# A change to a kernel

A Trainium2 kernel in Tile for eight cores. Each change is traced through the code before it is run; then its result is given, and at the end why.

## The inputs

From the reference program:

~~~python
D_MODEL = 1024
BATCH = 1
SEQ = 512
DEPTH = 1
HEAD_DIM = 64
MIX_WIDTH = D_MODEL
N_GROUPS = 4
GROUP_WIDTH = MIX_WIDTH // N_GROUPS
HEADS_PER_GROUP = GROUP_WIDTH // HEAD_DIM
FOX_HEADS = HEADS_PER_GROUP
MOBA_HEADS = HEADS_PER_GROUP
SB_HEADS = HEADS_PER_GROUP
SWA_HEADS = HEADS_PER_GROUP
SWA_KV_HEADS = SWA_HEADS // 2
SWA_KV_WIDTH = SWA_KV_HEADS * HEAD_DIM
QUERY_BLOCK = 128
MOBA_BLOCK = 256
MOBA_TOPK = 3
MOBA_QUERY_CHUNK = 32
SWA_WINDOW = 128
NUM_BUCKETS = 32
REL_MAX_DISTANCE = 1024
RMS_EPS = 1e-6
FORGET_BIAS_INIT = 2.0
NEG_INF = -1e30
ATTN_SCALE = HEAD_DIM ** -0.5
SPLIT_SIZES = (
    GROUP_WIDTH, GROUP_WIDTH, GROUP_WIDTH, FOX_HEADS, GROUP_WIDTH,
    GROUP_WIDTH, GROUP_WIDTH, GROUP_WIDTH, GROUP_WIDTH,
    GROUP_WIDTH, GROUP_WIDTH, GROUP_WIDTH, GROUP_WIDTH,
    GROUP_WIDTH, SWA_KV_WIDTH, SWA_KV_WIDTH, GROUP_WIDTH,
)
IN_WIDTH = sum(SPLIT_SIZES)
kernel_name = 'hybrid_fox_moba_stickbreak_swa_block'
_drawn_inputs = setup_float32
def setup_float32(seed: int = 0) -> dict:
    key = jax.random.key(0)
    ks = jax.random.split(key, 10)
    x = jax.random.normal(ks[0], (BATCH, SEQ, D_MODEL), jnp.float32)
    norm_gain = 1.0 + 0.02 * jax.random.normal(ks[1], (DEPTH, D_MODEL), jnp.float32)
    w_in = jax.random.normal(ks[2], (DEPTH, D_MODEL, IN_WIDTH), jnp.float32) * D_MODEL ** -0.5
    b_forget = FORGET_BIAS_INIT + 0.1 * jax.random.normal(ks[3], (DEPTH, FOX_HEADS), jnp.float32)
    fox_qk_gain = 1.0 + 0.02 * jax.random.normal(ks[4], (DEPTH, 2, HEAD_DIM), jnp.float32)
    moba_qk_gain = 1.0 + 0.02 * jax.random.normal(ks[5], (DEPTH, 2, HEAD_DIM), jnp.float32)
    swa_qk_gain = 1.0 + 0.02 * jax.random.normal(ks[6], (DEPTH, 2, HEAD_DIM), jnp.float32)
    sinks = 0.5 * jax.random.normal(ks[7], (DEPTH, SWA_HEADS), jnp.float32)
    w_out = jax.random.normal(ks[8], (DEPTH, MIX_WIDTH, D_MODEL), jnp.float32) * MIX_WIDTH ** -0.5
    rel_bias = 0.1 * jax.random.normal(ks[9], (NUM_BUCKETS, MOBA_HEADS + SWA_HEADS), jnp.float32)
    return {'x': x, 'norm_gain': norm_gain, 'w_in': w_in, 'b_forget': b_forget,
            'fox_qk_gain': fox_qk_gain, 'moba_qk_gain': moba_qk_gain, 'swa_qk_gain': swa_qk_gain,
            'sinks': sinks, 'w_out': w_out, 'rel_bias': rel_bias}
def setup_float32(seed=0):
    import zlib
    import numpy as np
    out = dict(_drawn_inputs(seed))
    spreads = {}
    factors = {'norm_gain': 6.858,
     'b_forget': 6.71,
     'fox_qk_gain': 8.0,
     'moba_qk_gain': 8.0,
     'swa_qk_gain': 8.0,
     'sinks': 8.0,
     'rel_bias': 8.0}
    for name, (base, spread) in spreads.items():
        noise = np.random.default_rng([zlib.crc32(name.encode()), seed]).standard_normal(out[name].shape)
        drawn = base * np.exp(spread * noise) if base else spread * noise
        out[name] = __import__('jax').numpy.asarray(drawn.astype(out[name].dtype))
    for name, factor in factors.items():
        out[name] = (out[name] * factor).astype(out[name].dtype)
    return out
def setup_inputs():
    return {k: jnp.asarray(v).astype(jnp.bfloat16) for k, v in setup_float32(0).items()}
~~~

## The kernel

This version passes the check below. Lines that stand in the diff are not repeated here, as marked.

~~~python
import math
import numpy as np
import ml_dtypes
from concourse import mybir, bass
from concourse.libnrt import PhysicalAddress, get_dma_mask_from_physical, logical_to_physical_core_id
from concourse.kernels.custom_comms.operand import DstId, remote_transfer
BF = mybir.dt.bfloat16
F16 = mybir.dt.float16
F32 = mybir.dt.float32
AF = mybir.ActivationFunctionType
OP = mybir.AluOpType
AX = mybir.AxisListType
NEG = -1e30
EPS = 1e-6
def input_shard_spec():
    return {}
def rel_bucket(dist):
    d = np.maximum(dist, 0)
    ratio = np.log(np.maximum(d, 1).astype(np.float32) / np.float32(16)) / np.float32(math.log(64.0))
    large = np.minimum(16 + (ratio * np.float32(16)).astype(np.int32), 31)
    return np.where(d < 16, d, large)
def masks(me, dests, per):
    taken, out = 0, {}
    for pd in sorted(dests, key=lambda d: bin(get_dma_mask_from_physical(me, d)).count("1")):
        free = get_dma_mask_from_physical(me, pd) & ~taken
        mine = [e for e in range(16) if free >> e & 1][:per]
        assert len(mine) == per
        out[pd] = sum(1 << e for e in mine)
        taken |= out[pd]
    return out
def consts():
    p = np.arange(128)[:, None]
    f = np.arange(128)[None, :]
    ident = (p == f).astype(np.float32)
    anti = (p + f == 127).astype(np.float32)
    causal = np.where(f > p, NEG, 0.0)
# ... lines 37 to 50 stand in the diff
    PE, ACT, DVE, POOL, SP = nc.tensor, nc.scalar, nc.vector, nc.gpsimd, nc.sync
    x, W, wout, out = ins["x"], ins["w_in"], ins["w_out"], outs[0]
    GROUPS = [list(range(8))]
    cb_np, oh_np = consts()
    cb_d = nc.inline_tensor(cb_np, name="cb_const")
    oh_d = nc.inline_tensor(oh_np, name="oh_const")
    nc_all = [mybir.EngineType.PE, mybir.EngineType.Activation, mybir.EngineType.DVE, mybir.EngineType.Pool, mybir.EngineType.SP]
# ... lines 58 to 67 stand in the diff
        ow = [T([128, 256], BF, f"o{w}") for w in range(2)]
        def arms():
            for arm in tc.SwitchCoreId([mybir.EngineType.Pool], n=128):
                rank = arm.logical % 8
                ph = [logical_to_physical_core_id(arm.logical - rank + r, arm.node_id_4, trn_type="TRN2") for r in range(8)]
                yield arm.pa.phys, rank, ph
        def send(pd, m, sem, src, dst):
            pa = PhysicalAddress.from_phys(pd)
            return remote_transfer(dst_ids=[DstId(rid=pa.rid, pnc=pa.pnc)], dma_engine_mask=m, remote_sem=sem, src=src, dst=dst)
        with tc.manual_schedule(), tc.collective(replica_groups=GROUPS, shared_outs=[t[:] for t in ya + oa], sems=4) as cc:
            cb = T([128, 5, 128], BF, "cb")
            cbv = cb_d[:, :].rearrange("p (a b) -> p a b", a=5)
            xt = T([128, 4, 1024], BF, "xt")
            for t in range(4):
# ... lines 82 to 97 stand in the diff
            onesb = T([128, 128], BF, "onesb")
            for z in (meanm, meanq, meank):
                DVE.memset(z[:], 0.0)
            DVE.memset(meanm[0:64, 0:64], 1.0 / 64)
            DVE.memset(meanm[64:128, 64:128], 1.0 / 64)
# ... lines 103 to 128 stand in the diff
            kvfix = ty * (h - (h >> 1)) * 64
            seg = {
                ("q", 0): o1 + ty * 2052, ("q", 1): o1 + ty * (3076 - 1028) + 1028,
                ("k", 0): o1 + ty * 2052 + 256, ("k", 1): o1 + ty * (3332 - 1284) + 1284 - kvfix,
                ("v", 0): o1 + ty * 2052 + 512, ("v", 1): o1 + ty * (3460 - 1540) + 1540 - kvfix,
                ("g", 0): o1 + ty * (2820 - 772) + 772, ("g", 1): o1 + ty * (3588 - 1796) + 1796,
            }
            bf_ = T([128, 1], BF, "bfcol")
            sk_ = T([128, 1], BF, "skcol")
            for n in "qkvg":
                for j in range(2):
                    off = nc.s_assert_within(seg[(n, j)], 0, 3844 - 64, skip_runtime_bounds_check_because="column offset of a head")
                    SP.dma_start(out=wr[n][:, :, 64 * j:64 * j + 64], in_=Wv[:, :, bass.ds(off, 64)])
                if n == "v":
                    SP.dma_start(out=wr["v"][:, :, 128:129], in_=Wv[:, :, bass.ds(h + 768, 1)])
# ... lines 144 to 161 stand in the diff
            id16 = T([128, 128], F16, "id16")
            DVE.tensor_copy(id16[:], ident)
            for t in range(4):
                tp = PS(f"tp{t}", BF)
# ... lines 166 to 181 stand in the diff
            ACT.activation(lns[:], ss[:], AF.Ln, scale=1.0 / 1024, bias=epsc[:])
# ... lines 183 to 189 stand in the diff
            def wfold(n):
                cols = 129 if n == "v" else 128
                w16[n] = T([128, 8, cols], F16, "w16" + n)
                for j in range(2):
                    sl = slice(64 * j, 64 * j + 64)
                    DVE.tensor_tensor(w16[n][:, :, sl], wr[n][:, :, sl], gb[:], op=OP.mult)
                if n == "v":
                    DVE.tensor_tensor(w16[n][:, :, 128:129], wr[n][:, :, 128:129], gn[:].unsqueeze(2), op=OP.mult)
# ... lines 198 to 241 stand in the diff
            up32 = T([128, 128], F32, "up32")
            POOL.tensor_copy(up32[:], upper)
            uf = T([128, 4], F32, "uf")
# ... lines 245 to 262 stand in the diff
                def s0(self):
# ... lines 264 to 277 stand in the diff
                    self.pt = PS("pt" + self.tag)
# ... lines 279 to 294 stand in the diff
                    PE.matmul(po[:, sl], lhsT=a, rhs=b, start=n == 0, stop=n == len(ops) - 1)
            def ymul(po, i):
# ... lines 297 to 339 stand in the diff
                    DVE.tensor_scalar(uf[:, t:t + 1], vp[:, 256 * (t % 2) + 128:256 * (t % 2) + 129], rr[:, t:t + 1], bf32[:],
                                      op0=OP.mult, op1=OP.add)
                au = T([128, 4], F32, "au")
                ACT.activation(au[:], uf[:], AF.Abs)
                ACT.activation(au[:], au[:], AF.Exp, scale=-1.0)
# ... lines 345 to 366 stand in the diff
                    DVE.scalar_tensor_tensor(r3, neg, -1.0, cpad[:, :, 0:1], op0=OP.mult, op1=OP.subtract)
                    DVE.tensor_copy(cpad[:, :, 1:2], r3)
                    DVE.tensor_tensor(cpad[:, :, 2:3], r3, cpad[:, :, 1:2], op=OP.subtract)
                def crows():
                    cr = PS("cr", BF)
# ... lines 372 to 388 stand in the diff
                    PE.matmul(sc[:, S - 128:S], lhsT=ident, rhs=causal, start=False, stop=False)
                    PE.matmul(sc[:, 0:S], lhsT=qf[:, S - 128:S], rhs=kz[0][:, 0:S], start=False, stop=True)
                def mk_unit(j, i):
                    S = 128 * i + 128
# ... lines 393 to 431 stand in the diff
                    return bass.AP(tensor=a.tensor, offset=a.offset + n - 1, ap=[ap[0], [-1, n]])
# ... lines 433 to 506 stand in the diff
                for c in range(8):
                    for q in range(4):
                        PE.matmul(op_[32 * q:32 * q + 32, 0:256], lhsT=ya[w][:, c, :], rhs=wo[:, c, 256 * q:256 * q + 256],
                                  start=c == 0, stop=c == 7)
                DVE.tensor_tensor(ow[w][:], op_[:, 0:256], xr[w][:], op=OP.add)
                for me, rank, ph in arms():
                    m = get_dma_mask_from_physical(me, ph[0])
                    m = sum(1 << e for e in [e for e in range(16) if m >> e & 1][:8])
                    cc.remote_dma_fused([send(ph[0], m, cc.sems[2 + w].sem, ow[w][:], oa[w][:, rank, :])])
                    if rank == 0:
                        cc.wait_inc(cc.sems[2 + w], 64, acquire=[oa[w][:]])
        with tc.If(pall == 0):
            for w in (1, 0):
                ov = out[0, 256 * w:256 * w + 256, :].rearrange("(r t) (q j) -> q t r j", r=8, q=4)
                for q in range(4):
                    (SP if q % 2 else ACT).dma_start(out=ov[q], in_=oa[w][32 * q:32 * q + 32])
~~~

## The check

Each version is built for the chip and then run in the instruction-level simulator with its race detector on. The run must end, and the outputs must be finite and agree with the reference within bounds. A version can fail by a data race, a semaphore race, a deadlock, NaN or inf, wrong values, a read of memory that it has not written, or a refusal by the build. The simulator fills memory that was never written with NaN and refuses most reads of bytes that still belong to an earlier tile. Tile gives a tile its slot at its first write; tiles of one tag take their slots in the order in which the code first writes them, while other ready work may be reordered; a deadlock over slots is found when the kernel is built.

## Change 1, to the kernel above

~~~diff
--- before.py
+++ after.py
@@ -37,14 +37,12 @@
     strict = np.where(f >= p, NEG, 0.0)
     upper = (p <= f).astype(np.float32)
     cb = np.concatenate([ident, anti, causal, strict, upper], 1).astype(ml_dtypes.bfloat16)
-    oh = np.zeros((64, 1024), np.float32)
+    oh = np.zeros((64, 2, 640), np.float32)
     for w in range(640):
         d = 511 - w
-        oh[rel_bucket(np.array(d)) if d >= 0 else 32, w] = 1.0 if d >= 0 else NEG
-    for w in range(384):
-        d = 255 - w
+        oh[rel_bucket(np.array(d)) if d >= 0 else 32, 0, w] = 1.0 if d >= 0 else NEG
         ok = 0 <= d < 128
-        oh[rel_bucket(np.array(d)) if ok else 32, 640 + w] = 1.0 if ok else NEG
+        oh[rel_bucket(np.array(d)) if ok else 32, 1, w] = 1.0 if ok else NEG
     return cb, oh.astype(ml_dtypes.bfloat16)
 def kernel(tc, ins, outs):
     nc = tc.nc
@@ -58,10 +56,16 @@
     with tc.sbuf_pool(name="sb", bufs=1) as sb, tc.psum_pool(name="ps", bufs=1) as pp:
         def T(shape, dt, name):
             return sb.tile(shape, dt, name=name)
-        def PS(name, dt=F32, shape=None):
-            return pp.tile(shape or [128, 512 if dt == F32 else 1024], dt, name=name, tag="ps", bufs=7)
-        def PO(name):
-            return pp.tile([128, 512], F32, name=name, tag="po", bufs=1)
+        banks = [pp.tile([128, 512], F32, name=f"bank{i}") for i in range(8)]
+        rot = {"list": [3, 4, 5, 6], "n": 0}
+        def PS(name, dt=F32, bank=None):
+            if bank is None:
+                bank = rot["list"][rot["n"] % len(rot["list"])]
+                rot["n"] += 1
+            ap = banks[bank][:]
+            return ap if dt == F32 else ap.bitcast(dt)
+        def rotate(*order):
+            rot["list"], rot["n"] = list(order), 0
         yw = [T([128, 256], BF, f"y{w}") for w in range(2)]
         ya = [T([128, 8, 32], BF, f"ya{w}") for w in range(2)]
         oa = [T([128, 8, 256], BF, f"oa{w}") for w in range(2)]
@@ -82,16 +86,24 @@
                 (SP if t % 2 == 0 else ACT).dma_start(out=xt[:, t, :], in_=x[0, 128 * t:128 * t + 128, :])
                 if t == 0:
                     ACT.dma_start(out=cb[:, 0, :], in_=cbv[:, 0, :])
-            pall = nc.partition_id()
             gn = T([128, 8], BF, "gn")
-            oh = T([64, 1024], BF, "oh")
+            oh = T([64, 640], BF, "oh")
             relx = T([64, 128], BF, "relx")
             gt = T([128, 128], BF, "gt")
             warm = T([128, 512], BF, "warm")
             DVE.memset(warm[:], 0.0)
+            wp = PS("wp")
+            for _ in range(6):
+                PE.matmul(wp[:], lhsT=warm[:, 0:128], rhs=warm[:], start=True, stop=True)
+            POOL.dma_start(out=gn[:], in_=ins["norm_gain"][0].rearrange("(p k) -> p k", p=128))
             DVE.memset(relx[:], 0.0)
             DVE.memset(relx[32:64, :], 1.0)
             DVE.memset(gt[:], 1.0)
+            ACT.preload_act_table_set("natural_log_exp_and_others")
+            pall = nc.partition_id()
+            ty = pall >> 2
+            h = pall & 3
+            ty1 = nc.s_assert_within(ty, 0, 1, skip_runtime_bounds_check_because="core index is below 8")
             meanm = T([128, 128], BF, "meanm")
             meanq = T([128, 128], BF, "meanq")
             meank = T([128, 128], BF, "meank")
@@ -103,26 +115,28 @@
             DVE.memset(meanq[64:128, 0:64], 1.0 / 64)
             DVE.memset(meank[64:128, 64:128], 1.0 / 64)
             DVE.memset(onesb[:], 1.0)
+            ones16 = T([128, 128], F16, "ones16")
+            DVE.memset(ones16[:], 1.0)
             ones32 = T([128, 128], F32, "ones32")
             DVE.memset(ones32[:], 1.0)
             epsc = T([128, 1], F32, "epsc")
             DVE.memset(epsc[:], EPS)
-            POOL.dma_start(out=gn[:], in_=ins["norm_gain"][0].rearrange("(p k) -> p k", p=128))
             POOL.dma_start(out=relx[0:32, 0:1], in_=ins["rel_bias"][:, bass.ds(pall, 1)])
-            POOL.dma_start(out=oh[:], in_=oh_d[:, :])
+            POOL.dma_start(out=oh[:], in_=oh_d[:, :, :].rearrange("k a b -> k (a b)")[:, bass.ds(ty1 * 640, 640)])
             POOL.dma_start(out=gt[0:2, 0:64], in_=ins["fox_qk_gain"][0])
             POOL.dma_start(out=gt[0:2, 64:128], in_=ins["moba_qk_gain"][0])
             POOL.dma_start(out=gt[2:4, 64:128], in_=ins["swa_qk_gain"][0])
             vz = [T([128, 4, 128], F16, f"vz{j}") for j in range(2)]
             kz = [T([128, 512], F16, f"kz{j}") for j in range(2)]
             cpad = T([128, 4, 128], BF, "cpad")
+            qs = T([128, 512], F16, "qs")
+            qw = T([128, 512], F16, "qw")
             gb = T([128, 8, 64], BF, "gb")
             POOL.tensor_copy(gb[:], gn[:].unsqueeze(2).to_broadcast([128, 8, 64]))
             for z in (*vz, *kz, cpad):
                 POOL.memset(z[:], 0.0)
-            ACT.preload_act_table_set("natural_log_exp_and_others")
-            ty = pall >> 2
-            h = pall & 3
+            POOL.memset(qs[64:128, :], 0.0)
+            POOL.memset(qw[0:64, :], 0.0)
             Wv = W[0].rearrange("(p k) e -> p k e", p=128)
             wr = {n: T([128, 8, 129 if n == "v" else 128], BF, "wr" + n) for n in "qkvg"}
             o1 = h * 64
@@ -144,18 +158,11 @@
                     SP.dma_start(out=bf_[:], in_=ins["b_forget"][0:1, bass.ds(h, 1)].to_broadcast([128, 1]))
                     SP.dma_start(out=sk_[:], in_=ins["sinks"][0:1, bass.ds(h, 1)].to_broadcast([128, 1]))
             SP.dma_start(out=cb[:, 1:5, :], in_=cbv[:, 1:5, :])
+            ext = T([1, 640], BF, "ext")
+            BT = T([128, 512], BF, "BT")
             wo = T([128, 8, 1024], BF, "wo")
-            for a in range(4):
-                SP.dma_start(out=wo[64 * (a % 2):64 * (a % 2) + 64, 4 * (a // 2):4 * (a // 2) + 4, :],
-                             in_=wout[0, 256 * a:256 * a + 256, :].rearrange("(c p) e -> p c e", p=64))
             xr = [T([128, 256], BF, f"xr{w}") for w in range(2)]
-            for w in range(2):
-                for q in range(4):
-                    SP.dma_start(out=xr[w][32 * q:32 * q + 32, :], in_=x[0, bass.ds(pall * 32 + 256 * w, 32), 256 * q:256 * q + 256])
             ident, anti, causal, strict, upper = (cb[:, a, :] for a in range(5))
-            wp = PS("wp")
-            for _ in range(8):
-                PE.matmul(wp[:], lhsT=warm[:, 0:128], rhs=warm[:], start=True, stop=True)
             xT = T([128, 8, 512], BF, "xT")
             ss = T([128, 4], F32, "ss")
             junk = T([128, 1024], BF, "junk")
@@ -166,16 +173,7 @@
                 xv = xt[:, t, :].rearrange("p (d k) -> p k d", k=8)
                 for k in range(8):
                     PE.transpose(tp[:, 128 * k:128 * k + 128], xv[:, k, :], ident)
-                tv = tp[:].rearrange("p (k t) -> p k t", k=8)
-                sl = slice(128 * t, 128 * t + 128)
-                if t < 3:
-                    DVE.tensor_copy(xT[:, :, sl], tv)
-                else:
-                    DVE.tensor_copy(xT[:, 0:5, sl], tv[:, 0:5, :])
-                    ACT.copy(xT[:, 5:8, sl], tv[:, 5:8, :])
-                if t < 2:
-                    ACT.activation(junk[:], xt[:, t, :], AF.Square, accum_out=ss[:, t:t + 1])
-            for t in range(2, 4):
+                DVE.tensor_copy(xT[:, :, 128 * t:128 * t + 128], tp[:].rearrange("p (k t) -> p k t", k=8))
                 ACT.activation(junk[:], xt[:, t, :], AF.Square, accum_out=ss[:, t:t + 1])
             lns = T([128, 4], F32, "lns")
             rr = T([128, 4], F32, "rr")
@@ -183,7 +181,7 @@
             ACT.activation(rr[:], lns[:], AF.Exp, scale=-0.5)
             bt0, bt1 = PS("bt0"), PS("bt1")
             PE.matmul(bt0[:], lhsT=relx[:], rhs=oh[:, 0:512], start=True, stop=True)
-            PE.matmul(bt1[:], lhsT=relx[:], rhs=oh[:, 512:1024], start=True, stop=True)
+            PE.matmul(bt1[:, 0:128], lhsT=relx[:], rhs=oh[:, 512:640], start=True, stop=True)
             gtp = PS("gtp", BF)
             PE.transpose(gtp[:, 0:128], gt[:], ident)
             w16 = {}
@@ -198,44 +196,47 @@
             def projT(n, ks=range(8)):
                 for k in ks:
                     PE.matmul(pj[n][:], lhsT=w16[n][:, k, :], rhs=xT[:, k, :], start=k == 0, stop=k == 7)
-            pj = {"q": PS("pjq")}
+            pj = {"q": PS("pjq", bank=0)}
             qp = pj["q"]
             wfold("q")
             projT("q")
-            ext = T([1, 1024], BF, "ext")
             gc = T([128, 4], F32, "gc")
             DVE.tensor_copy(ext[:, 0:512], bt0[0:1, :])
-            DVE.tensor_copy(ext[:, 512:1024], bt1[0:1, :])
+            DVE.tensor_copy(ext[:, 512:640], bt1[0:1, 0:128])
             DVE.tensor_copy(gc[:], gtp[:, 0:4])
-            BT = T([128, 512], BF, "BT")
-            src = ext[0:1, bass.ds(nc.s_assert_within(ty * 384, 0, 384, skip_runtime_bounds_check_because="ty is 0 or 1"), 512)]
-            ap = [list(q) for q in src.ap]
-            src = bass.AP(tensor=src.tensor, offset=src.offset, ap=[ap[0], [1, 128], [1, 512]])
-            POOL.dma_start(out=BT[:], in_=src)
+            src = ext[0:1, 0:512]
+            src = bass.AP(tensor=src.tensor, offset=src.offset, ap=[list(src.ap[0]), [1, 128], [1, 512]])
+            SP.dma_start(out=BT[:], in_=src)
+            for a in range(4):
+                SP.dma_start(out=wo[64 * (a % 2):64 * (a % 2) + 64, 4 * (a // 2):4 * (a // 2) + 4, :],
+                             in_=wout[0, 256 * a:256 * a + 256, :].rearrange("(c p) e -> p c e", p=64))
+            for w in range(2):
+                for q in range(4):
+                    SP.dma_start(out=xr[w][32 * q:32 * q + 32, :], in_=x[0, bass.ds(pall * 32 + 256 * w, 32), 256 * q:256 * q + 256])
             DVE.tensor_scalar(gc[:, 1:2], gc[:, 1:2], 0.125, None, op0=OP.mult)
             DVE.tensor_scalar(gc[:, 3:4], gc[:, 3:4], 0.125, None, op0=OP.mult)
             sq = T([128, 512], BF, "sqq")
             ACT.activation(sq[:], qp[:], AF.Square)
+            wfold("k")
+            pj["k"] = kp = PS("pjk", bank=1)
+            projT("k", range(6))
+            sk2 = T([128, 512], BF, "sqk")
             ep = T([128, 4], F32, "ep")
+            r64 = T([128, 4], F32, "r64")
             DVE.tensor_scalar(ep[:], ss[:], EPS / 1024, EPS * EPS, op0=OP.mult, op1=OP.add)
-            wfold("k")
-            pj["k"] = kp = PS("pjk")
-            projT("k")
-            sk2 = T([128, 512], BF, "sqk")
+            DVE.tensor_scalar(r64[:], rr[:], 64.0, None, op0=OP.mult)
             de = T([128, 4, 128], BF, "de")
-            dh = T([128, 4, 128], BF, "dh")
-            dl = T([128, 4, 128], BF, "dl")
+            dh = T([128, 4, 128], F16, "dh")
+            for t in range(4):
+                DVE.tensor_scalar(dh[:, t, :], ident, r64[:, t:t + 1], None, op0=OP.mult)
             for t in range(4):
                 DVE.tensor_scalar(de[:, t, :], ident, ep[:, t:t + 1], None, op0=OP.mult)
-            for t in range(4):
-                DVE.tensor_scalar(dh[:, t, :], ident, rr[:, t:t + 1], None, op0=OP.mult)
-                DVE.scalar_tensor_tensor(dl[:, t, :], ident, rr[:, t:t + 1], dh[:, t, :], op0=OP.mult, op1=OP.subtract)
             wfold("v")
             rp = PS("rp")
-            PE.matmul(rp[:], lhsT=onesb[:], rhs=dh[:].rearrange("p a b -> p (a b)"), start=True, stop=False)
-            PE.matmul(rp[:], lhsT=onesb[:], rhs=dl[:].rearrange("p a b -> p (a b)"), start=False, stop=True)
+            PE.matmul(rp[:], lhsT=ones16[:], rhs=dh[:].rearrange("p a b -> p (a b)"), start=True, stop=True)
+            projT("k", range(6, 8))
             rT = T([128, 512], F32, "rT")
-            ACT.copy(rT[:], rp[:])
+            ACT.activation(rT[:], rp[:], AF.Copy, scale=1.0 / 64)
             ACT.activation(sk2[:], kp[:], AF.Square)
             bf32 = T([128, 1], F32, "bf32")
             POOL.tensor_copy(bf32[:], bf_[:])
@@ -245,18 +246,16 @@
             gate = T([128, 512], F32, "gate")
             gg = T([128, 512], F32, "gg")
             qf = T([128, 512], F16, "qf")
+            cl = T([128, 512], F32, "cl")
             def2 = de[:].rearrange("p a b -> p (a b)")
             def proj_v(t, vp):
                 o = vp[:, 256 * (t % 2):256 * (t % 2) + 129]
                 for k in range(8):
                     PE.matmul(o, lhsT=xT[:, k, 128 * t:128 * t + 128], rhs=w16["v"][:, k, :], start=k == 0, stop=k == 7)
-            def evac_v(t, vp, eng=None):
+            def evac_v(t, vp):
                 for j in range(2):
                     src = vp[:, 256 * (t % 2) + 64 * j:256 * (t % 2) + 64 * j + 64]
-                    if eng is ACT:
-                        ACT.activation(vz[j][:, t, 64 * j:64 * j + 64], src, AF.Copy, scale=rr[:, t:t + 1])
-                    else:
-                        DVE.tensor_scalar(vz[j][:, t, 64 * j:64 * j + 64], src, rr[:, t:t + 1], None, op0=OP.mult)
+                    DVE.tensor_scalar(vz[j][:, t, 64 * j:64 * j + 64], src, rr[:, t:t + 1], None, op0=OP.mult)
             class Soft:
                 def __init__(self, tag, i, lo, hi, n, score, head):
                     self.tag, self.i, self.lo, self.hi, self.n, self.score, self.head = tag, i, lo, hi, n, score, head
@@ -264,14 +263,14 @@
                     self.sc = PS("sc" + self.tag)
                     self.score(self.sc, self.i)
                 def s1(self):
-                    t, w = self.tag, self.hi - self.lo
-                    self.nm = T([128, 1], F32, "nm" + t)
-                    v = self.sc[:, self.lo:self.hi]
-                    DVE.tensor_reduce(self.nm[:], v, axis=AX.X, op=OP.max, negate=True)
-                    self.P = T([128, w], F16, "P" + t)
+                    self.nm = T([128, 1], F32, "nm" + self.tag)
+                    DVE.tensor_reduce(self.nm[:], self.sc[:, self.lo:self.hi], axis=AX.X, op=OP.max, negate=True)
+                def s2(self):
+                    t = self.tag
+                    self.P = T([128, self.hi - self.lo], F16, "P" + t)
                     self.rs = T([128, 1], F32, "rs" + t)
-                    ACT.activation(self.P[:], v, AF.Exp, bias=self.nm[:], accum_out=self.rs[:])
-                def s2(self):
+                    ACT.activation(self.P[:], self.sc[:, self.lo:self.hi], AF.Exp, bias=self.nm[:], accum_out=self.rs[:])
+                def s3(self):
                     DVE.reciprocal(self.rs[:], self.rs[:])
                     self.dg = T([128, 128], F16, "dg" + self.tag)
                     DVE.tensor_scalar(self.dg[:], id16[:], self.rs[:], None, op0=OP.mult)
@@ -279,16 +278,14 @@
                     for j in range(self.n // 128):
                         sl = slice(128 * j, 128 * j + 128)
                         PE.matmul(self.pt[:, sl], lhsT=self.P[:, sl], rhs=self.dg[:], start=True, stop=True)
-                def s3(self):
+                def s4(self):
                     self.T = T([128, self.n], F16, "ptT" + self.tag)
                     evac(self.pt, self.T, self.n)
             def evac(pt, ptT, n):
-                if n >= 256:
-                    m = n // 2
+                m = {512: 256, 384: 128, 256: 128, 128: 0}[n]
+                if m:
                     DVE.tensor_copy(ptT[:, 0:m], pt[:, 0:m])
-                    ACT.copy(ptT[:, m:n], pt[:, m:n])
-                else:
-                    DVE.tensor_copy(ptT[:], pt[:, 0:n])
+                ACT.copy(ptT[:, m:n], pt[:, m:n])
             def pv(po, i, ops):
                 sl = slice(128 * i, 128 * i + 128)
                 for n, (a, b) in enumerate(ops):
@@ -297,43 +294,52 @@
                 sl = slice(128 * i, 128 * i + 128)
                 w, r = i // 2, 128 * (i % 2)
                 DVE.tensor_tensor(yw[w][:, r:r + 128], po[:, sl], gate[:, sl], op=OP.mult)
-            def pipeline(units, done, hooks={}):
-                N = len(units)
-                units[0].s0()
-                for n in range(N + 3):
+            def exchange(w):
+                for me, rank, ph in arms():
+                    mk_ = masks(me, ph, 2)
+                    cc.remote_dma_fused([send(pd, mk_[pd], cc.sems[w].sem, yw[w][:, 32 * r:32 * r + 32], ya[w][:, rank, :])
+                                         for r, pd in enumerate(ph)])
+            class Pipe:
+                def __init__(self, units, done, hooks={}):
+                    self.u, self.done, self.hooks = units, done, hooks
+                def start(self):
+                    for n in range(min(2, len(self.u))):
+                        self.u[n].s0()
+                    self.u[0].s1()
+                    self.u[0].s2()
+                def step(self, n):
+                    u, N = self.u, len(self.u)
+                    if n + 2 < N:
+                        u[n + 2].s0()
                     if n + 1 < N:
-                        units[n + 1].s0()
+                        u[n + 1].s1()
+                        u[n + 1].s2()
+                    if n < N:
+                        u[n].s3()
+                    if n in self.hooks:
+                        self.hooks[n]()
                     if 1 <= n <= N:
-                        units[n - 1].s2()
+                        self.done(u[n - 1])
                     if n < N:
-                        units[n].s1()
-                    if 1 <= n <= N:
-                        units[n - 1].s3()
-                    if n in hooks:
-                        hooks[n]()
-                    if 2 <= n <= N + 1:
-                        done(units[n - 2])
+                        u[n].s4()
+            st_a, st_b = {}, {}
+            rsq = T([128, 512], F32, "rsq")
+            rsk = T([128, 512], F32, "rsk")
+            po = PS("po", bank=7)
             with tc.If(pall < 4) as cmp:
-                rsq = T([128, 512], F32, "rsq")
-                rsk = T([128, 512], F32, "rsk")
-                mq = PS("mq")
+                mq, mk = PS("mq"), PS("mk")
+                vp0, vp1 = PS("vp0"), PS("vp1")
                 PE.matmul(mq[:], lhsT=onesb[:], rhs=def2, start=True, stop=False)
                 PE.matmul(mq[:], lhsT=meanm[:], rhs=sq[:], start=False, stop=True)
-                vp0 = PS("vp0")
+                PE.matmul(mk[:], lhsT=onesb[:], rhs=def2, start=True, stop=False)
                 proj_v(0, vp0)
-                proj_v(1, vp0)
-                mk = PS("mk")
-                PE.matmul(mk[:], lhsT=onesb[:], rhs=def2, start=True, stop=False)
                 PE.matmul(mk[:], lhsT=meanm[:], rhs=sk2[:], start=False, stop=True)
                 for m, r_ in ((mq, rsq), (mk, rsk)):
                     ACT.activation(r_[:], m[:], AF.Ln)
                     ACT.activation(r_[:], r_[:], AF.Exp, scale=-0.5)
-                vp1 = PS("vp1")
-                proj_v(2, vp1)
-                proj_v(3, vp1)
+                for t in range(1, 4):
+                    proj_v(t, (vp0, vp1)[t // 2])
                 wfold("g")
-                evac_v(0, vp0)
-                evac_v(1, vp0)
                 DVE.scalar_tensor_tensor(qf[:], qp[:], gc[:, 0:1], rsq[:], op0=OP.mult, op1=OP.mult)
                 for t in range(4):
                     vp = (vp0, vp1)[t // 2]
@@ -345,22 +351,21 @@
                 ACT.activation(au[:], au[:], AF.Ln, bias=1.0)
                 DVE.scalar_tensor_tensor(kz[1][64:128, :], kp[64:128, :], gc[64:128, 1:2], rsk[64:128, :], op0=OP.mult, op1=OP.mult)
                 lf = T([128, 4], F32, "lf")
+                pre = T([128, 5], F32, "pre")
+                DVE.memset(pre[:], 0.0)
                 DVE.scalar_tensor_tensor(lf[:], uf[:], 0.0, au[:], op0=OP.min, op1=OP.subtract)
-                evac_v(2, vp1)
-                evac_v(3, vp1)
-                pj["g"] = gp = PS("pjg")
-                projT("g", range(4))
+                DVE.tensor_tensor_scan(pre[:, 1:5], lf[:], lf[:], 0.0, op0=OP.add, op1=OP.bypass)
+                pj["g"] = gp = PS("pjg", bank=2)
                 def moba(sc, i):
                     S = 128 * i + 128
                     PE.matmul(sc[:, 0:S], lhsT=anti, rhs=BT[:, 384 - 128 * i:512], start=True, stop=False)
                     PE.matmul(sc[:, 0:S], lhsT=qf[:, S - 128:S], rhs=kz[1][:, 0:S], start=False, stop=True)
                 cp = PS("cp")
-                PE.matmul(cp[:, 0:4], lhsT=up32[:], rhs=lf[:], start=True, stop=False)
-                for t in range(1, 4):
-                    PE.matmul(cp[:, t:4], lhsT=ones32[:], rhs=lf[:, 0:4 - t], start=False, stop=t == 3)
                 crow = T([128, 512], BF, "crow")
                 res = T([128, 4], F32, "res")
-                def pieces():
+                def cumsum():
+                    PE.matmul(cp[:, 0:4], lhsT=up32[:], rhs=lf[:], start=True, stop=False)
+                    PE.matmul(cp[:, 0:4], lhsT=ones32[:], rhs=pre[:, 0:4], start=False, stop=True)
                     neg = cp[:, 0:4].unsqueeze(2)
                     r3 = res[:].unsqueeze(2)
                     DVE.tensor_scalar(cpad[:, :, 0:1], neg, -1.0, None, op0=OP.mult)
@@ -372,17 +377,6 @@
                     for t in range(4):
                         PE.transpose(cr[:, 128 * t:128 * t + 128], cpad[:, t, :], ident)
                     DVE.tensor_copy(crow[:], cr[:, 0:512])
-                cl = T([128, 512], F32, "cl")
-                def gates1():
-                    projT("g", range(4, 8))
-                    DVE.tensor_tensor(gg[:], gp[:], rT[:], op=OP.mult)
-                    POOL.tensor_scalar(cl[:], gg[:], -80.0, None, op0=OP.max)
-                def gates2():
-                    ACT.activation(cl[:], cl[:], AF.Exp, scale=-1.0)
-                    ACT.activation(cl[:], cl[:], AF.Ln, bias=1.0)
-                    ACT.activation(cl[:], cl[:], AF.Exp, scale=-1.0)
-                    POOL.tensor_tensor(gate[:], gg[:], cl[:], op=OP.mult)
-                po = PO("po_b")
                 def fox(sc, i):
                     S = 128 * i + 128
                     PE.matmul(sc[:, 0:S], lhsT=onesb[:], rhs=crow[:, 0:S], start=True, stop=False)
@@ -393,39 +387,54 @@
                     return Soft(f"{'fm'[j]}{i}", i, 0, S, S, moba if j else fox, j)
                 units = [mk_unit(j, i) for j, i in ((1, 3), (1, 2), (0, 3), (0, 2), (1, 1), (1, 0), (0, 1), (0, 0))]
                 prev = {}
-                def done(u):
+                def done_b(u):
                     if u.head == 1:
                         prev[u.i] = u
                         return
                     pv(po, u.i, [(vz[x.head][:, b, :], x.T[:, 128 * b:128 * b + 128]) for x in (prev[u.i], u) for b in range(u.i + 1)])
                     ymul(po, u.i)
-                def first():
-                    pieces()
-                    DVE.scalar_tensor_tensor(kz[0][0:64, :], kp[0:64, :], gc[0:64, 1:2], rsk[0:64, :], op0=OP.mult, op1=OP.mult)
-                    crows()
-                    gates1()
-                pipeline(units, done, {0: first, 2: gates2})
+                def gate1():
+                    DVE.tensor_tensor(gg[:], gp[:], rT[:], op=OP.mult)
+                    DVE.tensor_scalar(cl[:], gg[:], -80.0, None, op0=OP.max)
+                    ACT.activation(cl[:], cl[:], AF.Exp, scale=-1.0)
+                    ACT.activation(cl[:], cl[:], AF.Ln, bias=1.0)
+                    ACT.activation(cl[:], cl[:], AF.Exp, scale=-1.0)
+                    POOL.tensor_tensor(gate[:], gg[:], cl[:], op=OP.mult)
+                pb = Pipe(units, done_b, {1: gate1})
+                pb.u[0].s0()
+                pb.u[1].s0()
+                cumsum()
+                projT("g", range(4))
+                pb.u[0].s1()
+                pb.u[0].s2()
+                DVE.scalar_tensor_tensor(kz[0][0:64, :], kp[0:64, :], gc[0:64, 1:2], rsk[0:64, :], op0=OP.mult, op1=OP.mult)
+                pb.u[1].s1()
+                pb.u[1].s2()
+                crows()
+                for t in range(4):
+                    evac_v(t, (vp0, vp1)[t // 2])
+                projT("g", range(4, 8))
+                pb.u[2].s0()
+                pb.u[0].s3()
+                pb.u[0].s4()
+                for n in range(1, 5):
+                    pb.step(n)
             with cmp.Else():
-                ACT.preload_act_table_set("sigmoid_and_others")
-                rsa = T([128, 512], F32, "rsa")
-                DVE.scalar_tensor_tensor(qf[0:64, :], qp[0:64, :], 0.125, rT[0:64, :], op0=OP.mult, op1=OP.mult)
-                vp0 = PS("vp0")
-                proj_v(0, vp0)
-                proj_v(1, vp0)
-                wfold("g")
-                evac_v(0, vp0)
-                evac_v(1, vp0)
-                DVE.tensor_tensor(kz[0][0:64, :], kp[0:64, :], rT[0:64, :], op=OP.mult)
+                vp0, vp1 = PS("vp0"), PS("vp1")
+                DVE.scalar_tensor_tensor(qs[0:64, :], qp[0:64, :], 0.125, rT[0:64, :], op0=OP.mult, op1=OP.mult)
                 ma = PS("ma")
                 PE.matmul(ma[:], lhsT=onesb[:], rhs=def2, start=True, stop=False)
                 PE.matmul(ma[:], lhsT=meanq[:], rhs=sq[:], start=False, stop=False)
+                proj_v(0, vp0)
                 PE.matmul(ma[:], lhsT=meank[:], rhs=sk2[:], start=False, stop=True)
+                ACT.activation(rsq[:], ma[:], AF.Ln)
+                ACT.activation(rsq[:], rsq[:], AF.Exp, scale=-0.5)
+                ACT.preload_act_table_set("sigmoid_and_others")
+                DVE.tensor_tensor(kz[0][0:64, :], kp[0:64, :], rT[0:64, :], op=OP.mult)
                 bsw = T([128, 257], BF, "bsw")
                 POOL.tensor_copy(bsw[:, 0:256], BT[:, 256:512])
                 POOL.tensor_copy(bsw[:, 256:257], sk_[:])
                 sg = T([128, 512], F32, "sg")
-                po = PO("po_a")
-                DVE.memset(qf[64:128, :], 0.0)
                 def rev(t, n):
                     a = t[:, 0:n]
                     ap = [list(q) for q in a.ap]
@@ -433,74 +442,103 @@
                 class Stick:
                     def __init__(self, i):
                         self.i, self.S = i, 128 * i + 128
-                    def s0(self):
+                    def score(self):
                         i, S = self.i, self.S
                         self.sc = PS(f"zc{i}")
-                        PE.matmul(self.sc[:, 0:S], lhsT=qf[:, S - 128:S], rhs=kz[0][:, 0:S], start=True, stop=False)
+                        PE.matmul(self.sc[:, 0:S], lhsT=qs[:, S - 128:S], rhs=kz[0][:, 0:S], start=True, stop=False)
                         PE.matmul(self.sc[:, S - 128:S], lhsT=ident, rhs=strict, start=False, stop=True)
-                    def s1(self):
-                        i, S = self.i, self.S
-                        keep = T([128, S], F32, f"keep{i}")
-                        ACT.activation(keep[:], self.sc[:, 0:S], AF.Sigmoid, scale=-1.0)
-                        C = T([128, S + 1], F32, f"C{i}")
-                        POOL.memset(C[:, S:S + 1], 1.0)
-                        DVE.tensor_tensor_scan(rev(C, S), rev(keep, S), rev(keep, S), 1.0, op0=OP.mult, op1=OP.bypass)
-                        self.aa = T([128, S], F16, f"aa{i}")
-                        (POOL if i >= 2 else DVE).tensor_tensor(self.aa[:], C[:, 1:S + 1], C[:, 0:S], op=OP.subtract)
-                    def s2(self):
+                    def sig(self):
+                        self.keep = T([128, self.S], F32, f"keep{self.i}")
+                        ACT.activation(self.keep[:], self.sc[:, 0:self.S], AF.Sigmoid, scale=-1.0)
+                        self.C = T([128, self.S + 1], F32, f"C{self.i}")
+                        POOL.memset(self.C[:, self.S:self.S + 1], 1.0)
+                    def scan(self):
+                        S, C = self.S, self.C
+                        DVE.tensor_tensor_scan(rev(C, S), rev(self.keep, S), rev(self.keep, S), 1.0, op0=OP.mult, op1=OP.bypass)
+                        self.aa = T([128, S], F16, f"aa{self.i}")
+                        (POOL if self.i >= 2 else DVE).tensor_tensor(self.aa[:], C[:, 1:S + 1], C[:, 0:S], op=OP.subtract)
+                    def flip(self):
                         self.pt = PS(f"apt{self.i}", F16)
                         for b in range(self.i + 1):
                             PE.transpose(self.pt[:, 128 * b:128 * b + 128], self.aa[:, 128 * b:128 * b + 128], id16[:])
-                    def s3(self):
+                    def out(self):
                         self.T = T([128, self.S], F16, f"aptT{self.i}")
-                        ACT.copy(self.T[:], self.pt[:, 0:self.S])
+                        DVE.tensor_copy(self.T[:], self.pt[:, 0:self.S])
                 def swa(sc, i):
                     lo = 128 if i == 0 else 0
                     k0 = 128 * (i - 1) + lo
                     PE.matmul(sc[:, lo:257], lhsT=anti, rhs=bsw[:, lo:257], start=True, stop=False)
                     PE.matmul(sc[:, lo:256], lhsT=qw[:, 128 * i:128 * i + 128], rhs=kz[1][:, k0:128 * i + 128], start=False, stop=True)
-                sticks = [Stick(i) for i in (3, 2, 1, 0)]
-                qw = T([128, 512], F16, "qw")
-                POOL.memset(qw[0:64, :], 0.0)
-                for st in sticks[:2]:
-                    st.s0()
-                for st in sticks[:2]:
-                    st.s1()
-                vp1 = PS("vp1")
-                proj_v(2, vp1)
-                proj_v(3, vp1)
-                for st in sticks[2:]:
-                    st.s0()
-                for st in sticks[2:]:
-                    st.s1()
-                pj["g"] = gp = PS("pjg")
-                projT("g")
-                evac_v(2, vp1)
-                evac_v(3, vp1)
-                DVE.tensor_tensor(gg[:], gp[:], rT[:], op=OP.mult)
-                ACT.activation(sg[:], gg[:], AF.Sigmoid)
-                POOL.tensor_tensor(gate[:], gg[:], sg[:], op=OP.mult)
-                ACT.preload_act_table_set("natural_log_exp_and_others")
-                ACT.activation(rsa[:], ma[:], AF.Ln)
-                ACT.activation(rsa[:], rsa[:], AF.Exp, scale=-0.5)
-                for st in sticks:
-                    st.s2()
-                    st.s3()
-                DVE.scalar_tensor_tensor(qw[64:128, :], qp[64:128, :], gc[64:128, 2:3], rsa[0:64, :], op0=OP.mult, op1=OP.mult)
-                DVE.scalar_tensor_tensor(kz[1][64:128, :], kp[64:128, :], gc[64:128, 3:4], rsa[64:128, :], op0=OP.mult, op1=OP.mult)
-                def done(u):
+                s3_, s2_, s1_, s0_ = sticks = [Stick(i) for i in (3, 2, 1, 0)]
+                swas = [Soft(f"w{i}", i, 128 if i == 0 else 0, 257, 128 if i == 0 else 256, swa, 1) for i in (3, 2, 1, 0)]
+                def done_a(u):
                     i = u.i
                     st = sticks[3 - i]
                     nb = u.n // 128
                     pv(po, i, [(vz[0][:, b, :], st.T[:, 128 * b:128 * b + 128]) for b in range(i + 1)]
                        + [(vz[1][:, i - nb + 1 + b, :], u.T[:, 128 * b:128 * b + 128]) for b in range(nb)])
                     ymul(po, i)
-                pipeline([Soft(f"w{i}", i, 128 if i == 0 else 0, 257, 128 if i == 0 else 256, swa, 1) for i in (3, 2, 1, 0)], done)
-            for w in (1, 0):
-                for me, rank, ph in arms():
-                    mk_ = masks(me, ph, 2)
-                    cc.remote_dma_fused([send(pd, mk_[pd], cc.sems[w].sem, yw[w][:, 32 * r:32 * r + 32], ya[w][:, rank, :])
-                                         for r, pd in enumerate(ph)])
+                proj_v(1, vp0)
+                s3_.score()
+                wfold("g")
+                DVE.scalar_tensor_tensor(qw[64:128, :], qp[64:128, :], gc[64:128, 2:3], rsq[0:64, :], op0=OP.mult, op1=OP.mult)
+                DVE.scalar_tensor_tensor(kz[1][64:128, :], kp[64:128, :], gc[64:128, 3:4], rsq[64:128, :], op0=OP.mult, op1=OP.mult)
+                s3_.sig()
+                proj_v(2, vp1)
+                s2_.score()
+                s2_.sig()
+                proj_v(3, vp1)
+                s1_.score()
+                s0_.score()
+                s1_.sig()
+                s0_.sig()
+                evac_v(0, vp0)
+                evac_v(1, vp0)
+                s3_.scan()
+                pj["g"] = gp = PS("pjg", bank=2)
+                projT("g")
+                s2_.scan()
+                swas[0].s0()
+                swas[1].s0()
+                s3_.flip()
+                DVE.tensor_tensor(gg[:], gp[:], rT[:], op=OP.mult)
+                ACT.activation(sg[:], gg[:], AF.Sigmoid)
+                ACT.preload_act_table_set("natural_log_exp_and_others")
+                POOL.tensor_tensor(gate[:], gg[:], sg[:], op=OP.mult)
+                swas[0].s1()
+                swas[0].s2()
+                swas[1].s1()
+                swas[1].s2()
+                s2_.flip()
+                s1_.scan()
+                s3_.out()
+                swas[2].s0()
+                swas[0].s3()
+                evac_v(2, vp1)
+                evac_v(3, vp1)
+                s2_.out()
+                swas[0].s4()
+                pa = Pipe(swas, done_a)
+                s0_.scan()
+                pa.step(1)
+                s1_.flip()
+                s0_.flip()
+                pa.u[3].s1()
+                pa.u[3].s2()
+                s1_.out()
+                s0_.out()
+                pa.done(pa.u[1])
+            exchange(1)
+            with tc.If(pall < 4) as cmp:
+                for n in range(5, 9):
+                    pb.step(n)
+            with cmp.Else():
+                for n in (2, 3):
+                    pa.u[n].s3()
+                    pa.u[n].s4()
+                for n in (2, 3):
+                    pa.done(pa.u[n])
+            exchange(0)
             for w in (1, 0):
                 cc.wait_inc(cc.sems[w], 16, acquire=[ya[w][:]])
                 op_ = PS(f"op{w}")
~~~

### Trace

1. The hunks, in order.
- `oh` becomes [64, 2, 640], with one 640-wide table per core type.
- The PSUM pool becomes eight persistent tiles `bank0..bank7`. `PS` returns an AP of a fixed bank or of a rotation over [3, 4, 5, 6], and `rotate` is defined.
- The loads of `gn`, `oh`, `wo` and `xr` and the warm matmuls move. `ones16`, `qs` and `qw` appear.
- `ext` shrinks to 640, and the `BT` DMA moves to SP.
- `dh` becomes F16 with scale 64, and `dl` goes.
- `Soft` gets five stages, `Pipe` replaces `pipeline`, and `exchange(w)` is a function.
- Both arms are re-ordered. `pre` with a scan replaces the cumulative matmuls.
- A second If/Else finishes the remaining units between `exchange(1)` and `exchange(0)`.

2. Bias table. Core type 0 reads `oh` columns 0:640 and type 1 reads 640:1280, chosen by `bass.ds(ty1 * 640, 640)`. Column w means distance 511 - w. The old SWA table meant 255 - w, read from 640 - 256 = 384 onward of `ext`. The SWA code now reads `BT[:, 256:512]`, as before. With `ty*384` the old `ext` window [384, 896) held d = 511 - w up to column 639, then d = 255 - w from 640. Old `BT` column 256 started at `ext` column 640, so d = 255. New column 256 gives d = 511 - 256 = 255, so they match. The highest read of `ext` is 127 + 511 = 638 < 640. This closes.

3. `dh` is `r64 = 64*rr` on the diagonal in F16, summed by `ones16`, then scaled by `1.0 / 64`. With x of unit variance, rr is near 1 and 64 fits in F16. The rounding error is about 2^-11. This closes on the range.

4. Prefix sum. `pre` is zeroed, and the scan writes `pre[:, 1:5]` as inclusive sums. `pre[:, 0:4]` is therefore the sum of earlier tiles, times all ones, added to the `up32` triangle. It equals the old four matmuls. F32 meets F32. Closes.

5. Bank rotation before the arms, with counter n starting at 0 and bank = [3,4,5,6][n % 4]. wp n0→3, tp0 n1→4, tp1→5, tp2→6, tp3 n4→3, bt0 n5→4, bt1→5, gtp n7→6, rp n8→3. `pjq` = 0, `pjk` = 1, `po` = 7. Each `tp` is copied to `xT` in its own trip, and `ext` and `gc` are filled before `rp`. Nothing live is overwritten so far.

6. Does anything reset the counter? `rotate` is defined in the new lines, and no added line calls it. The unchanged lines come from a version that has no `rotate`. So n simply continues.

7. Fox/MoBA arm. mq n9→4, mk n10→5, vp0 n11→6, vp1 n12→3, cp n13→4. `rp` in 3 was read into `rT` before vp1 is written. mq is read by the Ln before cp's first write. The forget column is read from vp0 and vp1 into `uf` early. The V columns are read only by `evac_v`.

8. Is the V data still there when `evac_v` runs? Code order:
- `pb.u[0].s0()` takes n14→5; mk is already read.
- `pb.u[1].s0()` takes n15→6, which is vp0's bank. Unit 1 is (1, 2), S = 384, and `moba` writes `sc[:, 0:S]` with `start=True`.
- `crows()` takes cr n16→3, which is vp1's bank. It transposes over 512 BF columns, the first 1024 bytes.
- Only then does `for t in range(4): evac_v(t, (vp0, vp1)[t // 2])` run.

So V of tiles 0, 1 and 2 is gone. These are APs on one persistent tile, so dependency tracking orders the accesses as written: the overwrite first and the read after. It is neither a race nor a stale-slot refusal. Bytes of the same live tile are read, and they were written.

9. What does `evac_v` then read? `evac_v(0, vp0)` reads bank 6 columns 0:128, finite scores of query block 2 against key block 0. `evac_v(1, vp0)` reads columns 256:384, the diagonal block of that same unit. `moba` adds `BT[:, 384 - 256:512]` through `anti`. The column paired with key 256 + c is `BT` column 384 + c, whose entry in row r is `ext[r + 384 + c]`. For flipped row 127 - p that gives w = 511 - p + c, so d = p - c. For c > p, d < 0 and `oh` row 32 holds NEG = -1e30, times `relx` 1.0. So half of that block is about -1e30.

10. The destination is `vz`, F16. `DVE.tensor_scalar(vz[j]..., src, rr[:, t:t + 1]...)` computes about -1e30 * 1 and narrows it to a format whose largest value is 65504. An ordinary conversion gives -inf. The PV matmul then multiplies -inf by softmax weights, of which the masked ones are exactly 0, and 0 * inf is NaN. The Trainium skill does not say whether this narrowing saturates; if it did, the result would be finite and wrong.

11. Stick/SWA arm. Python continues the count after the first arm: u2.sc n17, pt0 18, u3.sc 19, pt1 20, u4.sc 21, pt2 22, u5.sc 23, pt3 24, u6.sc 25, pt4 26. So vp0 n27→6, vp1 n28→3, ma n29→4, zc3 n30→5, zc2 n31→6, zc1 n32→3, zc0 n33→4. `s2_.score()` writes bank 6 columns 0:384 and `s1_.score()` writes bank 3 columns 0:256, both before `evac_v(0, vp0)` and `evac_v(2, vp1)`. zc2 also adds `strict`, -1e30, in columns 256:384, exactly what `evac_v(1, vp0)` reads. The same -inf appears in `vz` here. ma is read by the Ln before zc0 overwrites it.

12. Later rotation in that arm: swa0 n34→5, swa1→6, apt3→3, apt2→4, swa2 n38→5, pt0 n39→6, swa3 n40→3, pt1 n41→4, apt1→5, apt0 n43→6. Each earlier occupant is read first: `s3_.out()` comes before n40 and `s2_.out()` before n41. In the second If, u7.sc is n44→3, while the pending u6.sc sits in bank 4 (n25). It is read by `s1`/`s2` before pt5 takes n45→4. These close, so the damage is confined to V.

13. Exchange order. Fox steps 3 and 4 finish `done` for f3 and f2, so `yw[1]` is complete before `exchange(1)`. The SWA arm calls `done` for units 0 and 1. Steps 5 to 8 and the second Else fill `yw[0]` before `exchange(0)`. The w = 1 then w = 0 send order and the 16 count are unchanged. Closes.

14. Legality. `bitcast` views stay 2 KiB per bank. GpSimd gets no PSUM operand: `cl` and `gate` use SBUF inputs. `qs` halves and `qw` halves are zeroed or written before use. No refusal shows.

15. Ranking. The certain fault on every schedule is that the V projections in banks 6 and 3 are overwritten before `evac_v` in both arms. The overwritten columns of tile 1 hold -1e30 and are narrowed to F16, so infinity appears in `vz` and NaN in `po`, before any output comparison. Finite wrong values would be the outcome only if the narrowing clamps. The forecast is inf or NaN on the way.

Verdict before the run: it produces NaN or inf (chance of passing: 3 in 100).

### Result

The version produced NaN or inf.

~~~text
concourse.bass_interp.WorkerFailure: Worker process crashed during simulation: 1 (exit code 1), 2 (exit code 1), 3 (exit code 1), 4 (exit code 1), 5 (exit code 1), 6 (exit code 1), 7 (exit code 1), 8 (exit code 1)
Worker 1 raised bass_rust.NonfiniteError: the PE array's copy of I-513's weights has 6112 nonfinite elements, 37.3046875%
(The other workers' errors are in this exception's `raised`, and on stderr.)
~~~

## Trying a fix

Steps 8 to 11 found it. The message's 6112 is 64 + 65 + ... + 127: the entries with c > p in columns 64:128, which `evac_v(1, vp0)` puts into `vz[1]`. Both arms must empty `vp0` and `vp1` before their banks are taken again.

~~~diff
--- before.py
+++ after.py
@@ -403,4 +403,6 @@
                 pb = Pipe(units, done_b, {1: gate1})
                 pb.u[0].s0()
+                for t in range(4):
+                    evac_v(t, (vp0, vp1)[t // 2])
                 pb.u[1].s0()
                 cumsum()
@@ -412,6 +414,4 @@
                 pb.u[1].s2()
                 crows()
-                for t in range(4):
-                    evac_v(t, (vp0, vp1)[t // 2])
                 projT("g", range(4, 8))
                 pb.u[2].s0()
@@ -486,13 +486,15 @@
                 s3_.sig()
                 proj_v(2, vp1)
+                evac_v(0, vp0)
+                evac_v(1, vp0)
                 s2_.score()
                 s2_.sig()
                 proj_v(3, vp1)
+                evac_v(2, vp1)
+                evac_v(3, vp1)
                 s1_.score()
                 s0_.score()
                 s1_.sig()
                 s0_.sig()
-                evac_v(0, vp0)
-                evac_v(1, vp0)
                 s3_.scan()
                 pj["g"] = gp = PS("pjg", bank=2)
@@ -515,6 +517,4 @@
                 swas[2].s0()
                 swas[0].s3()
-                evac_v(2, vp1)
-                evac_v(3, vp1)
                 s2_.out()
                 swas[0].s4()
~~~

Every V tile now reaches `vz` before bank 6 or bank 3 gets scores or `crow` pieces, in both arms. No call of `PS` moves, so the rotation and every later occupant stay as traced. The moved copies need only earlier work, such as the projections and `rr`, so no cycle of waits arises. What remains is a fault the infinity hid: the second If reading tiles from the first, or the coarser `dh` against the bounds. Chance of passing: 84 in 100.

The patched version passed the check.

The run confirms, in the simulator and not on a chip, that copying V out before banks 6 and 3 are taken again ends the fault, in both arms together; neither arm's hunk was tried alone. The patch cures it. `pb.u[1].s0()` and `s2_.score()` now wait for the `vp0` copies, and `crows()` and `s1_.score()` for the `vp1` copies. By the code, `evac_v` of tiles 2 and 3 in the first arm could stand as late as just before `crows()`.

## Why change 1 failed

`PS` now hands out fixed banks by a Python counter, so no tile is released or waited for: the next occupant's writes replace the bytes they land on, and Tile keeps conflicting accesses in the order in which the code writes them. Before the change, tagged tiles (`tag="ps", bufs=7`) kept a slot until its last reader.

The overwrite stands in program order, so by the code a chip would lose V too, whatever its F16 narrowing does (not run).

The trace in hindsight. Steps 8, 9 and 11 decided it, and their bank counts and masks hold. Step 1 slips in two details: the load of `oh` is rewritten where it stood and does not move, and `qw` is moved up from the second arm rather than new. Neither changes the forecast. The doubt in step 10, whether narrowing -1e30 to F16 saturates, is settled for the simulator: it gives nonfinite values, caught in the PE weights before step 10's 0 * inf is needed. It stays open for the chip. Step 11's overwrite in the other arm is not pinned by the printed message, since `strict` would mask 6176 elements in `vz[1]`. The patched version moves those copies too. Step 12's bank counts for the later units stay in force, because the patch moves no call of `PS`.

To carry over. When pooled PSUM tiles are replaced by fixed banks handed out by a counter, number every allocation through both arms and check, along each path that a core runs, that each occupant's last use stands, in code order, before a later occupant's first write to the same bytes.
